# A change to a kernel

A Trainium2 kernel in Tile for eight cores. Each change is traced through the code before it is run; then its result is given, and at the end why.

## The inputs

From the reference program:

~~~python
D_MODEL = 2048
BATCH = 1
SEQ = 512
DEPTH = 1
MIX_WIDTH = D_MODEL
ATTN_WIDTH = MIX_WIDTH // 2
DELTA_WIDTH = MIX_WIDTH - ATTN_WIDTH
ATTN_HEAD_DIM = 64
N_ATTN_HEADS = ATTN_WIDTH // ATTN_HEAD_DIM
N_KV_HEADS = N_ATTN_HEADS // 4
GQA_GROUP = N_ATTN_HEADS // N_KV_HEADS
WINDOW = 128
ATTN_BLOCK = 128
NEG_INF = -1e30
N_BUCKETS = 32
MAX_DISTANCE = 128
DELTA_HEAD_DIM = 128
N_DELTA_HEADS = DELTA_WIDTH // DELTA_HEAD_DIM
CONV_WIDTH = 4
CHUNK = 64
D_FF = 4 * D_MODEL
DN_ALPHA = (2.0 * DEPTH) ** 0.25
DN_BETA = (8.0 * DEPTH) ** -0.25
LN_EPS = 1e-5
RMS_EPS = 1e-6
COL_ATTN_Q = N_ATTN_HEADS * ATTN_HEAD_DIM
COL_ATTN_KV = N_KV_HEADS * ATTN_HEAD_DIM
COL_DELTA_QKV = 3 * DELTA_WIDTH
COL_DELTA_SCALAR = N_DELTA_HEADS
COL_DELTA_Z = DELTA_WIDTH
N_IN_COLS = COL_ATTN_Q + 2 * COL_ATTN_KV + COL_DELTA_QKV + 2 * COL_DELTA_SCALAR + COL_DELTA_Z
kernel_name = "hymba_swa_sink_gdn_deepnorm"
_drawn_inputs = setup_float32
def setup_float32(seed: int = 0) -> dict:
    key = jax.random.key(0)
    ks = jax.random.split(key, 16)
    f32 = jnp.float32
    x = jax.random.normal(ks[0], (BATCH, SEQ, D_MODEL), f32)
    w_in = jax.random.normal(ks[1], (DEPTH, D_MODEL, N_IN_COLS), f32) * D_MODEL ** -0.5
    conv_w = jax.random.normal(ks[2], (DEPTH, CONV_WIDTH, 1, COL_DELTA_QKV), f32) * CONV_WIDTH ** -0.5
    a_log = jnp.log(jax.random.uniform(ks[3], (DEPTH, N_DELTA_HEADS), f32, 1.0, 16.0))
    dt = jnp.exp(jax.random.uniform(ks[4], (DEPTH, N_DELTA_HEADS), f32, math.log(1e-3), math.log(1e-1)))
    dt_bias = dt + jnp.log(-jnp.expm1(-dt))
    delta_norm_w = 1.0 + 0.02 * jax.random.normal(ks[5], (DEPTH, DELTA_HEAD_DIM), f32)
    attn_sinks = 0.5 * jax.random.normal(ks[6], (DEPTH, N_ATTN_HEADS), f32)
    rel_bias = 0.5 * jax.random.normal(ks[7], (N_BUCKETS, N_ATTN_HEADS), f32)
    w_o = jax.random.normal(ks[8], (DEPTH, MIX_WIDTH, D_MODEL), f32) * (MIX_WIDTH ** -0.5 * DN_BETA)
    ln1_g = 1.0 + 0.02 * jax.random.normal(ks[9], (DEPTH, D_MODEL), f32)
    ln1_b = 0.02 * jax.random.normal(ks[10], (DEPTH, D_MODEL), f32)
    w_up = jax.random.normal(ks[11], (DEPTH, D_MODEL, D_FF), f32) * D_MODEL ** -0.5
    w_down = jax.random.normal(ks[12], (DEPTH, D_FF, D_MODEL), f32) * (D_FF ** -0.5 * DN_BETA)
    ln2_g = 1.0 + 0.02 * jax.random.normal(ks[13], (DEPTH, D_MODEL), f32)
    ln2_b = 0.02 * jax.random.normal(ks[14], (DEPTH, D_MODEL), f32)
    return {"x": x, "w_in": w_in, "conv_w": conv_w, "a_log": a_log, "dt_bias": dt_bias,
            "delta_norm_w": delta_norm_w, "attn_sinks": attn_sinks, "rel_bias": rel_bias,
            "w_o": w_o, "ln1_g": ln1_g, "ln1_b": ln1_b, "w_up": w_up, "w_down": w_down,
            "ln2_g": ln2_g, "ln2_b": ln2_b}
def setup_float32(seed=0):
    import zlib
    import numpy as np
    out = dict(_drawn_inputs(seed))
    spreads = {}
    factors = {'delta_norm_w': 8.0,
     'attn_sinks': 32.018,
     'ln1_g': 2.673,
     'ln1_b': 2.728,
     'ln2_g': 7.702,
     'ln2_b': 7.738,
     'rel_bias': 4.371}
    for name, (base, spread) in spreads.items():
        noise = np.random.default_rng([zlib.crc32(name.encode()), seed]).standard_normal(out[name].shape)
        drawn = base * np.exp(spread * noise) if base else spread * noise
        out[name] = __import__('jax').numpy.asarray(drawn.astype(out[name].dtype))
    for name, factor in factors.items():
        out[name] = (out[name] * factor).astype(out[name].dtype)
    return out
def setup_inputs():
    return {k: jnp.asarray(v).astype(jnp.bfloat16) for k, v in setup_float32(0).items()}
~~~

## The kernel

This version passes the check below.

~~~python
import math
import ml_dtypes
import numpy as np
import concourse.bass as bass
from concourse import mybir
AF = mybir.ActivationFunctionType
ALU = mybir.AluOpType
AX = mybir.AxisListType
BF = mybir.dt.bfloat16
F32 = mybir.dt.float32
ALL = ("core_a", "core_b", "hbm")
GROUPS = [list(range(8))]
S = 512
D = 2048
KT = 16
T = 128
NP = S // T
NC = T // 128
ALPHA = 2.0 ** 0.25
LN_EPS = 1e-5
RMS_EPS = 1e-6
def input_shard_spec():
    return {
        "a_log": (None, ALL),
        "dt_bias": (None, ALL),
        "attn_sinks": (None, ALL),
        "rel_bias": (None, ALL),
        "w_o": (None, None, ALL),
        "ln1_g": (None, ALL),
        "ln1_b": (None, ALL),
        "w_up": (None, None, ALL),
        "w_down": (None, ALL, None),
    }
def _bucket(n):
    n = np.maximum(n, 0)
    nf = np.maximum(n, 1).astype(np.float32)
    large = 16 + (np.log(nf / np.float32(16)) / np.float32(math.log(8.0)) * np.float32(16)).astype(np.int32)
    return np.where(n < 16, n, np.minimum(large, 31))
def _consts():
    i = np.arange(128)
    row, col = i[:, None], i[None, :]
    ident = (row == col).astype(np.float32)
    anti = (row == 127 - col).astype(np.float32)
    mats = [ident, anti, np.ones((128, 128), np.float32), np.full((128, 128), 1.0 / 128, np.float32)]
    for a, b in ((0, 1), (1, 3), (3, 5), (5, 7)):
        m = (row // (1 << b) == col // (1 << b)) & (row // (1 << a) < col // (1 << a))
        mats.append(-m.astype(np.float32))
    cb = np.concatenate(mats, axis=1).astype(ml_dtypes.bfloat16)
    tri = (row <= col).astype(np.float32)
    mask_t = np.where(row <= col, 0.0, -1e30).astype(np.float32)
    blk8 = (row // 8 == col // 8) / float(D)
    cf = np.concatenate([tri, mask_t, blk8], axis=1).astype(np.float32)
    oh = np.zeros((33, 384), np.float32)
    for m in range(384):
        dist = 255 - m
        if 0 <= dist < 128:
            oh[int(_bucket(np.array([dist]))[0]), m] = 8.0
        else:
            oh[32, m] = -8e30
    sel = (i[None, :] % 8 == np.arange(8)[:, None]).astype(ml_dtypes.bfloat16)
    return cb, cf, oh.astype(ml_dtypes.bfloat16), sel
def kernel(tc, ins, outs):
    nc = tc.nc
    out = outs[0]
    x = ins["x"][0]
    w_in = ins["w_in"][0].rearrange("(k p) n -> p k n", p=128)
    cb_np, cf_np, oh_np, sel_np = _consts()
    sel_d = nc.inline_tensor(sel_np, "selc")
    cb_d, cf_d, oh_d = nc.inline_tensor(cb_np, "cbc"), nc.inline_tensor(cf_np, "cfc"), nc.inline_tensor(oh_np, "ohc")
    from contextlib import ExitStack
    with ExitStack() as es:
        cp = es.enter_context(tc.sbuf_pool(name="cp", bufs=1))
        wp = es.enter_context(tc.sbuf_pool(name="wp", bufs=2))
        ps = es.enter_context(tc.psum_pool(name="ps", bufs=1))
        ep = es.enter_context(tc.sbuf_pool(name="ep", bufs=1))
        dp = es.enter_context(tc.tile_pool(name="dp", bufs=1, space=bass.MemoryType.DRAM))
        def const(shape, dt, name):
            return cp.tile(shape, dt, name=name)
        single = {"oa"}
        def work(shape, dt, name, bufs=None):
            return wp.tile(shape, dt, name=name, bufs=bufs or (1 if name in single else 2))
        def psum(kind, shape, name, dt=F32):
            return ps.tile(shape, dt, name=name, tag=kind, bufs={"mm": 3, "cv": 1, "dl": 2, "at": 1, "op": 1}[kind])
        last_in = {}
        def chain(ptile, first, last):
            key = id(ptile)
            if key in last_in:
                tc.add_manual_dep(
                    first.ins, last_in[key][1].ins.name,
                    mybir.DependencyInfo(mybir.DependencyClass.NoSync, mybir.DependencyReason.DATA),
                    reason="accumulation groups in one bank run one after another",
                )
            last_in[key] = (ptile, last)
        def group(ptile, out_ap, pairs):
            first = None
            n = len(pairs)
            for j, (l, r) in enumerate(pairs):
                m = nc.tensor.matmul(out_ap, lhsT=l, rhs=r, start=(j == 0), stop=(j == n - 1))
                first = first or m
            chain(ptile, first, m)
        def act(o, i, f, **kw):
            nc.scalar.activation(out=o, in_=i, func=f, **kw)
        def silu(o, e, c):
            act(e, c, AF.Exp, scale=-1.0)
            nc.vector.tensor_scalar(out=e, in0=e, scalar1=1e18, scalar2=None, op0=ALU.min)
            act(e, e, AF.Ln, bias=1.0)
            act(e, e, AF.Exp, scale=-1.0)
            nc.vector.tensor_tensor(out=o, in0=c, in1=e, op=ALU.mult)
        cb = const([128, 8, 128], BF, "cb")
        cf = const([128, 3, 128], F32, "cf")
        ident, anti, ones, ones128 = (cb[:, j, :] for j in range(4))
        tri, mask_t, blk8 = (cf[:, j, :] for j in range(3))
        xT = ep.tile([128, KT, S], BF, name="xT")
        pid = nc.sync.partition_id()
        pid_a = nc.scalar.partition_id()
        pid_v = nc.vector.partition_id()
        def load_x(b):
            t = ep.tile([128, D], BF, name="xtok", tag="xtok", bufs=2)
            nc.sync.dma_start(out=t[:], in_=x[b * 128:(b + 1) * 128, :])
            return t
        def load_w(name, off, width, eng, p):
            t = ep.tile([128, KT, 128], BF, name=name, tag=name, bufs=1)
            eng.dma_start(out=t[:], in_=w_in[:, :, bass.ds(p * width + off, 128)])
            return t
        nc.scalar.preload_act_table_set("natural_log_exp_and_others")
        kvh = nc.sync.snap(pid // 2)
        sy, sc_q, gp = nc.sync, nc.scalar, nc.gpsimd
        cbv = cb_d[:, :].rearrange("p (a b) -> p a b", b=128)
        sy.dma_start(out=cb[:, 0:1, :], in_=cbv[:, 0:1, :])
        xtok = {0: load_x(0)}
        rb = const([33, 2], BF, "rb")
        nc.vector.memset(rb[32:33, :], 1.0)
        gp.dma_start(out=rb[0:32, :], in_=ins["rel_bias"][:, :])
        oh = const([33, 384], BF, "oh")
        gp.dma_start(out=oh[:], in_=oh_d[:, :])
        wab = const([128, KT, 16], BF, "wab")
        sc_q.dma_start(out=wab[:], in_=w_in[:, :, 4608:4624])
        cw_b = const([128, 3, 4], BF, "cw_b")
        for s in range(3):
            sc_q.dma_start(
                out=cw_b[:, s, :],
                in_=ins["conv_w"][0, :, 0, bass.ds(pid_a * 128 + s * 1024, 128)].rearrange("t p -> p t"),
                allow_slow_non_contiguous=True,
            )
        sc_b = const([128, 4], BF, "sc_b")
        gp.dma_start(out=sc_b[:, 0:1], in_=ins["a_log"][:, :].to_broadcast([128, 1]))
        gp.dma_start(out=sc_b[:, 1:2], in_=ins["dt_bias"][:, :].to_broadcast([128, 1]))
        gp.dma_start(out=sc_b[:, 2:4], in_=ins["attn_sinks"][:, :].to_broadcast([128, 2]))
        wk = load_w("wk", 1536 + 1024, 128, sy, pid)
        wq = load_w("wq", 1536, 128, sy, pid)
        wv = load_w("wv", 1536 + 2048, 128, sy, pid)
        sy.dma_start(out=cf[:], in_=cf_d[:, :].rearrange("p (a b) -> p a b", b=128))
        sy.dma_start(out=cb[:, 1:8, :], in_=cbv[:, 1:8, :])
        xtok[1] = load_x(1)
        wtok = ep.tile([128, KT, 66], BF, name="wtok")
        for j in range(2):
            nc.vector.tensor_scalar(
                out=wtok[:, :, 64 + j:65 + j], in0=wab[:, :, bass.ds(pid_v + 8 * j, 1)],
                scalar1=1.0 - 2.0 * j, scalar2=None, op0=ALU.mult,
            )
        wkk = ep.tile([128, KT, 128], BF, name="wkk", tag="wkk", bufs=1)
        sy.dma_start(out=wkk[:, :, 0:64], in_=w_in[:, :, bass.ds(kvh * 64 + 1024, 64)])
        sy.dma_start(out=wtok[:, :, 0:64], in_=w_in[:, :, bass.ds(kvh * 64 + 1280, 64)])
        wqa = load_w("wqa", 0, 128, sy, pid)
        wz = load_w("wz", 4624, 128, sy, pid)
        xtok[2] = load_x(2)
        xtok[3] = load_x(3)
        dn_b = const([128, 1], BF, "dn_b")
        gp.dma_start(out=dn_b[:], in_=ins["delta_norm_w"].rearrange("o p -> p o"), allow_slow_non_contiguous=True)
        l1_b = const([128, 2, 2], BF, "l1_b")
        gp.dma_start(out=l1_b[:, 0, :], in_=ins["ln1_g"][0].rearrange("(c p) -> p c", p=128), allow_slow_non_contiguous=True)
        gp.dma_start(out=l1_b[:, 1, :], in_=ins["ln1_b"][0].rearrange("(c p) -> p c", p=128), allow_slow_non_contiguous=True)
        l2s = const([8, 2, 256], BF, "l2s")
        gp.dma_start(out=l2s[:, 0, :], in_=ins["ln2_g"][0].rearrange("(d f) -> d f", d=8))
        gp.dma_start(out=l2s[:, 1, :], in_=ins["ln2_b"][0].rearrange("(d f) -> d f", d=8))
        sel8 = const([8, 128], BF, "sel8")
        gp.dma_start(out=sel8[:], in_=sel_d[:, :])
        wo = const([128, KT, 256], BF, "wo")
        sy.dma_start(out=wo[:], in_=ins["w_o"][0].rearrange("(k p) n -> p k n", p=128))
        wup = [const([128, 4, 1024], BF, f"wup{q}") for q in range(4)]
        def load_up(q, after=None):
            if after is not None:
                nc.vector.tensor_copy(out=wup[q][0:1, 0, 0:1], in_=after)
            sy.dma_start(out=wup[q][:], in_=ins["w_up"][0, q * 512:(q + 1) * 512, :].rearrange("(k p) n -> p k n", p=128))
        load_up(0)
        p_r = psum("at", [2, 384], "p_r")
        group(p_r, p_r[:], [(rb[:], oh[:])])
        rvec = const([2, 384], BF, "rvec")
        nc.vector.tensor_copy(out=rvec[:], in_=p_r[:])
        brev = const([128, 2, 256], BF, "brev")
        rdram = dp.tile([2, 384], BF, name="rdram")
        nc.scalar.dma_start(out=rdram[:], in_=rvec[:])
        rd_ap = rdram[:]
        nc.scalar.dma_start(
            out=brev[:],
            in_=bass.AP(tensor=rd_ap.tensor, offset=rd_ap.offset, ap=[[1, 128], [384, 2], [1, 256]]),
        )
        nc.gpsimd.tensor_copy(out=wkk[:, :, 64:128], in_=wkk[:, :, 0:64])
        cw = const([128, 3, 4], F32, "cw")
        nc.vector.tensor_copy(out=cw[:], in_=cw_b[:])
        diag = const([128, 3, 4, 128], BF, "diag")
        for s in (1, 0, 2):
            for t in range(4):
                nc.vector.tensor_scalar(out=diag[:, s, t, :], in0=ident, scalar1=cw[:, s, t:t + 1], scalar2=None, op0=ALU.mult)
        sc = const([128, 4], F32, "sc")
        nc.vector.tensor_copy(out=sc[:], in_=sc_b[:])
        nea = const([128, 1], F32, "nea")
        act(nea[:], sc[:, 0:1], AF.Exp)
        nc.vector.tensor_scalar(out=nea[:], in0=nea[:], scalar1=-1.0, scalar2=None, op0=ALU.mult)
        dt0 = const([128, 2], F32, "dt0")
        nc.vector.memset(dt0[:], 0.0)
        nc.vector.tensor_copy(out=dt0[:, 0:1], in_=sc[:, 1:2])
        sink8 = const([128, 2], F32, "sink8")
        nc.vector.tensor_scalar(out=sink8[:], in0=sc[:, 2:4], scalar1=8.0, scalar2=None, op0=ALU.mult)
        dnw = const([128, 1], F32, "dnw")
        nc.vector.tensor_copy(out=dnw[:], in_=dn_b[:])
        l1 = const([128, 2, 2], F32, "l1")
        nc.vector.tensor_copy(out=l1[:], in_=l1_b[:])
        epsr = const([128, 3], F32, "epsr")
        nc.vector.memset(epsr[:, 0:1], RMS_EPS)
        nc.vector.memset(epsr[:, 1:2], 128.0 * RMS_EPS)
        nc.vector.memset(epsr[:, 2:3], LN_EPS)
        avg = const([8, 128], F32, "avg")
        nc.vector.memset(avg[:], 1.0 / D)
        l2 = const([128, 2, 256], F32, "l2")
        p_l2 = psum("at", [128, 512], "p_l2")
        group(p_l2, p_l2[:], [(sel8[:], l2s[:].rearrange("p a f -> p (a f)"))])
        nc.vector.tensor_copy(out=l2[:].rearrange("p a f -> p (a f)"), in_=p_l2[:])
        raw = const([128, 3, 3 + S], BF, "raw")
        nc.vector.memset(raw[:, :, 0:3], 0.0)
        qz = const([128, 2, S], BF, "qz")
        nc.vector.memset(qz[:], 0.0)
        kk = const([128, S], BF, "kk")
        vv = const([128, 4, 2, 64], BF, "vv")
        qkt = const([128, 2, 3, 128], BF, "qkt")
        for j in range(2):
            nc.vector.tensor_copy(out=qkt[:, j, 2, :], in_=ident)
        state = {"s": None, "done": -1}
        arrive = {"x": [3.6, 19.0, 32.0, 33.6], "k": 8.5, "q": 11.5, "v": 14.5, "kk": 20.5, "tv": 22.0, "qa": 25.0, "z": 28.0}
        tasks = []
        clock = {"t": 0.0}
        def spawn(prio, gen, delay=0.0, at=0.0):
            tasks.append([prio, max(clock["t"] + delay, at), gen])
        def run():
            while tasks:
                ready = [t for t in tasks if t[1] <= clock["t"] + 1e-9]
                if not ready:
                    clock["t"] = min(t[1] for t in tasks)
                    continue
                t = min(ready, key=lambda e: e[0])
                try:
                    pe, lat, at = next(t[2])
                except StopIteration:
                    tasks.remove(t)
                    continue
                clock["t"] += pe
                t[1] = max(clock["t"] + lat, at)
        G16 = 1.06
        def inproj(p):
            t0 = p * T
            ts = slice(t0, t0 + T)
            ar = {k: (v if p == 0 else 0.0) for k, v in arrive.items() if k != "x"}
            for hf in range(2):
                pt = psum("mm", [128, 8, 128], "pt_x", BF)
                for j in range(8):
                    k = hf * 8 + j
                    nc.tensor.transpose(pt[:, j, :], xtok[p][:, k * 128:(k + 1) * 128], ident)
                dst = xT[:, hf * 8:(hf + 1) * 8, ts]
                if hf == 0:
                    nc.vector.tensor_copy(out=dst, in_=pt[:])
                    yield 0.53, 0, 0
                else:
                    nc.scalar.copy(out=dst, in_=pt[:])
                    yield 0.53, 1.1, ar["k"]
            pm = psum("mm", [128, 512], "pm_in")
            group(pm, pm[:, T:2 * T], [(wk[:, k, :], xT[:, k, ts]) for k in range(KT)])
            yield G16, 0, 0
            pt = psum("mm", [128, 2], "pm_ab")
            group(pt, pt[:], [(xT[:, k, ts], wtok[:, k, 64:66]) for k in range(KT)])
            u = work([128, 2], F32, "u")
            nc.vector.tensor_tensor(out=u[:], in0=pt[:], in1=dt0[:], op=ALU.add)
            yield 0.4, 0, ar["q"]
            group(pm, pm[:, 0:T], [(wq[:, k, :], xT[:, k, ts]) for k in range(KT)])
            yield G16, 0, ar["v"]
            group(pm, pm[:, 2 * T:3 * T], [(wv[:, k, :], xT[:, k, ts]) for k in range(KT)])
            nc.scalar.copy(out=raw[:, :, 3 + t0:3 + t0 + T], in_=pm[:, 0:3 * T].rearrange("p (s t) -> p s t", s=3))
            R = {"need": 2, "mixT": work([128, 2, T], BF, "mixT")}
            yield G16, 0, ar["kk"]
            spawn(1 + 0.1 * p, delta(p, R, u), 0.5)
            pt = psum("mm", [128, 128], "pm_kk")
            group(pt, pt[:], [(wkk[:, k, :], xT[:, k, ts]) for k in range(KT)])
            nc.scalar.copy(out=kk[:, ts], in_=pt[:])
            yield G16, 0, ar["tv"]
            pt = psum("mm", [128, 64], "pm_v")
            group(pt, pt[:], [(xT[:, k, ts], wtok[:, k, 0:64]) for k in range(KT)])
            nc.vector.tensor_copy(out=vv[:, p, :, :], in_=pt[:].unsqueeze(1).to_broadcast([128, 2, 64]))
            yield 0.53, 0, ar["qa"]
            pt = psum("mm", [128, 128], "pm_qa")
            group(pt, pt[:], [(wqa[:, k, :], xT[:, k, ts]) for k in range(KT)])
            nc.vector.tensor_copy(out=qz[0:64, 0, ts], in_=pt[0:64, :])
            nc.scalar.copy(out=qz[64:128, 1, ts], in_=pt[64:128, :])
            yield G16, 0, ar["z"]
            spawn(2 + 0.1 * p, attention(p, R), 0.6)
            pt = psum("mm", [128, 128], "pm_z")
            group(pt, pt[:], [(wz[:, k, :], xT[:, k, ts]) for k in range(KT)])
            z = work([128, T], BF, "zraw")
            nc.scalar.copy(out=z[:], in_=pt[:])
            R["z"] = z
            yield G16, 0, 0
        def finish_mix(p, R):
            R["need"] -= 1
            if R["need"] == 0:
                spawn(0.01 * p, out_proj(p, R["mixT"]))
        def delta(p, R, u):
            t0 = p * T
            mixT = R["mixT"]
            p_c = psum("cv", [128, 3, T], "p_c")
            for s in (1, 0):
                group(p_c, p_c[:, s, :], [(diag[:, s, t, :], raw[:, s, t0 + t:t0 + t + T]) for t in range(4)])
            group(p_c, p_c[:, 2, :], [(raw[:, 2, t0 + t:t0 + t + 128], diag[:, 2, t, :]) for t in range(4)])
            nu = work([128, 2], F32, "nu")
            nc.vector.scalar_tensor_tensor(out=nu[:], in0=u[:], scalar=-1.0, in1=u[:], op0=ALU.mult, op1=ALU.min)
            act(nu[:], nu[:], AF.Exp)
            act(nu[:], nu[:], AF.Ln, bias=1.0)
            sp = work([128, 2], F32, "sp")
            nc.vector.scalar_tensor_tensor(out=sp[:], in0=u[:], scalar=0.0, in1=nu[:], op0=ALU.max, op1=ALU.add)
            gb = work([128, 128], F32, "gb")
            nc.vector.tensor_scalar(out=gb[:], in0=sp[:, 0:1].to_broadcast([128, 128]), scalar1=nea[:], scalar2=None, op0=ALU.mult)
            beta = work([128, 1], F32, "beta")
            ec = work([128, 3, T], BF, "ec")
            sl = work([128, 3, T], BF, "sl")
            act(ec[:], p_c[:], AF.Exp, scale=-1.0)
            act(beta[:], sp[:, 1:2], AF.Exp, scale=-1.0)
            nc.vector.tensor_scalar(out=ec[:], in0=ec[:], scalar1=1e18, scalar2=None, op0=ALU.min)
            act(ec[:], ec[:], AF.Ln, bias=1.0)
            act(ec[:], ec[:], AF.Exp, scale=-1.0)
            yield 0.8, 0.6, 0
            D = psum("dl", [128, 4, 128], "p_d")
            Df = D[:].rearrange("p a b -> p (a b)")
            group(D, Df[:, 128:129], [(tri, gb[:, 0:1])])
            group(D, Df[:, 0:128], [(gb[:], tri)])
            gc = work([128, 2], F32, "gc")
            nc.vector.tensor_copy(out=gc[:], in_=Df[:, 127:129])
            dts = work([128, 128], F32, "dts")
            nc.vector.scalar_tensor_tensor(out=dts[:], in0=Df[:, 0:128], scalar=gc[:, 1:2], in1=mask_t, op0=ALU.subtract, op1=ALU.add)
            nc.vector.tensor_tensor(out=sl[:], in0=p_c[:], in1=ec[:], op=ALU.mult)
            sq = work([128, 2, T], BF, "sq")
            nc.vector.tensor_tensor(out=sq[:], in0=sl[:, 0:2, :], in1=sl[:, 0:2, :], op=ALU.mult)
            egl = work([128, 2], F32, "egl")
            act(egl[:], gc[:], AF.Exp)
            gl, eg = egl[:, 0:1], egl[:, 1:2]
            egb = work([128, T], BF, "egb")
            act(egb[:], Df[:, 0:128], AF.Exp)
            yield 0.55, 1.7, 0
            p_n = psum("cv", [128, 2, T], "p_n")
            group(p_n, p_n[:], [(ones, sq[:])])
            lnn = work([128, 2, T], F32, "lnn")
            act(lnn[:], p_n[:], AF.Ln, bias=epsr[:, 0:1])
            rn = work([128, 2, T], BF, "rn")
            act(rn[:], lnn[:], AF.Exp, scale=-0.5)
            qk = qkt[:, p % 2, :, :]
            nc.vector.tensor_tensor(out=qk[:, 0:2, :], in0=sl[:, 0:2, :], in1=rn[:], op=ALU.mult)
            qT, kT = qk[:, 0, :], qk[:, 1, :]
            dt_ = work([128, 128], BF, "dt_")
            act(dt_[:], dts[:], AF.Exp)
            yield 0.13, 1.4, 0
            p_k = psum("cv", [128, 3, 128], "p_k")
            group(p_k, p_k[:], [(kT, qk)])
            am = work([128, 128], BF, "am")
            nc.vector.scalar_tensor_tensor(out=am[:], in0=p_k[:, 1, :], scalar=beta[:], in1=dt_[:], op0=ALU.mult, op1=ALU.mult)
            lev = work([128, 4, 128], BF, "lev")
            nc.vector.tensor_tensor(out=lev[:], in0=cb[:, 4:8, :], in1=am[:].unsqueeze(1).to_broadcast([128, 4, 128]), op=ALU.mult)
            Y = work([128, 128], BF, "Y")
            nc.vector.tensor_tensor(out=Y[:], in0=ident, in1=lev[:, 0, :], op=ALU.add)
            kb = work([128, 128], BF, "kb")
            act(kb[:], p_k[:, 2, :], AF.Copy, scale=eg)
            kdl = work([128, 1], F32, "kdl")
            act(kdl[:], gc[:, 1:2], AF.Exp, scale=-1.0, bias=gc[:, 0:1])
            kd = work([128, 128], BF, "kd")
            act(kd[:], p_k[:, 2, :], AF.Copy, scale=kdl[:])
            yield 0.2, 1.2, 0
            group(D, D[:, 0, :], [(Y[:], ident)])
            X = work([128, 128], BF, "X")
            nc.vector.tensor_copy(out=X[:], in_=D[:, 0, :])
            at_ = work([128, 128], BF, "at_")
            nc.vector.tensor_tensor(out=at_[:], in0=p_k[:, 0, :], in1=dt_[:], op=ALU.mult)
            yield 0.07, 0.75, 0
            for l in range(1, 4):
                N = lev[:, l, :]
                group(D, D[:, 1, :], [(N, X[:])])
                group(D, D[:, 2, :], [(X[:], N)])
                P = work([128, 128], BF, "P")
                nc.vector.tensor_copy(out=P[:], in_=D[:, 1, :])
                PT = work([128, 128], BF, "PT")
                nc.scalar.copy(out=PT[:], in_=D[:, 2, :])
                yield 0.13, 0.75, 0
                group(D, D[:, 3, :], [(PT[:], P[:])])
                group(D, D[:, 0, :], [(ident, Y[:]), (P[:], Y[:])])
                Q = work([128, 128], BF, "Q")
                nc.vector.tensor_tensor(out=Q[:], in0=D[:, 3, :], in1=ident, op=ALU.add)
                WT = work([128, 128], BF, "WT")
                nc.scalar.copy(out=WT[:], in_=D[:, 0, :])
                if l == 1:
                    qd = work([128, T], BF, "qd")
                    nc.vector.tensor_tensor(out=qd[:], in0=qT, in1=egb[:], op=ALU.mult)
                yield 0.2, 0.75, 0
                if l < 3:
                    group(D, D[:, 1, :], [(WT[:], Q[:])])
                group(D, D[:, 2, :], [(Q[:], WT[:])])
                if l < 3:
                    X = work([128, 128], BF, "X")
                    nc.vector.tensor_copy(out=X[:], in_=D[:, 1, :])
                Y = work([128, 128], BF, "Y")
                nc.scalar.copy(out=Y[:], in_=D[:, 2, :])
                yield 0.13, 0.75, 0
            while state["done"] < p - 1 or "z" not in R:
                yield 0, 0.3, 0
            st = state["s"]
            prs = [(Y[:], sl[:, 2, :])]
            if st is not None:
                group(D, D[:, 0, :], [(kb[:], Y[:])])
                wT = work([128, 128], BF, "wT")
                act(wT[:], D[:, 0, :], AF.Copy, scale=-1.0)
                prs.append((wT[:], st[:]))
                yield 0.07, 0.6, 0
            group(D, D[:, 3, :], prs)
            vn = work([128, 128], BF, "vn")
            nc.vector.tensor_scalar(out=vn[:], in0=D[:, 3, :], scalar1=beta[:], scalar2=None, op0=ALU.mult)
            ez = work([128, T], BF, "ez")
            zs = work([128, T], BF, "zs")
            zg = work([128, T], BF, "zg")
            silu(zs[:], ez[:], R["z"][:])
            nc.vector.tensor_scalar(out=zg[:], in0=zs[:], scalar1=dnw[:], scalar2=None, op0=ALU.mult)
            yield 0.13, 0.6, 0
            prs = [(vn[:], at_[:])]
            if st is not None:
                prs.insert(0, (st[:], qd[:]))
            po = D[:, 2, :]
            group(D, po, prs)
            if p < NP - 1:
                group(D, D[:, 1, :], [(kd[:], vn[:])])
                sn = work([128, 128], BF, "sn", bufs=3)
                if st is None:
                    nc.vector.tensor_copy(out=sn[:], in_=D[:, 1, :])
                else:
                    nc.vector.scalar_tensor_tensor(out=sn[:], in0=st[:], scalar=gl, in1=D[:, 1, :], op0=ALU.mult, op1=ALU.add)
                state["s"] = sn
            state["done"] = p
            so = work([128, T], BF, "so")
            act(so[:], po, AF.Square)
            yield 0.2, 0.6, 0
            group(D, D[:, 0, :], [(ones128, so[:])])
            lno = work([128, T], F32, "lno")
            act(lno[:], D[:, 0, :], AF.Ln, bias=epsr[:, 1:2])
            ro = work([128, T], BF, "ro")
            act(ro[:], lno[:], AF.Exp, scale=-0.5)
            gate = work([128, T], BF, "gate")
            nc.vector.tensor_tensor(out=gate[:], in0=ro[:], in1=zg[:], op=ALU.mult)
            nc.vector.tensor_tensor(out=mixT[:, 1, :], in0=po, in1=gate[:], op=ALU.mult)
            yield 0.07, 1.2, 0
            finish_mix(p, R)
        def attention(b, R):
            mixT = R["mixT"]
            k0 = 128 if b == 0 else 0
            p_l = psum("at", [128, 2, 256], "p_l")
            for h in range(2):
                group(p_l, p_l[:, h, k0:256], [
                    (anti, brev[:, h, k0:256]),
                    (qz[:, h, b * 128:(b + 1) * 128], kk[:, b * 128 - 128 + k0:(b + 1) * 128]),
                ])
            mx = work([128, 2], F32, "mx")
            nc.vector.tensor_reduce(out=mx[:], in_=p_l[:, :, k0:256], axis=AX.X, op=ALU.max)
            nm = work([128, 2], F32, "nm")
            nc.vector.tensor_tensor(out=nm[:], in0=mx[:], in1=sink8[:], op=ALU.max)
            nc.vector.tensor_scalar(out=nm[:], in0=nm[:], scalar1=-0.125, scalar2=None, op0=ALU.mult)
            pe = work([128, 2, 256], BF, "pe")
            rs = work([128, 2], F32, "rs")
            for h in range(2):
                act(pe[:, h, k0:256], p_l[:, h, k0:256], AF.Exp, scale=0.125, bias=nm[:, h:h + 1], accum_out=rs[:, h:h + 1])
            es_ = work([128, 2], F32, "es_")
            nc.vector.tensor_tensor(out=es_[:], in0=sc[:, 2:4], in1=nm[:], op=ALU.add)
            act(es_[:], es_[:], AF.Exp)
            nc.vector.tensor_tensor(out=rs[:], in0=rs[:], in1=es_[:], op=ALU.add)
            nc.vector.reciprocal(out=rs[:], in_=rs[:])
            dr = work([128, 2, 128], BF, "dr")
            for h in range(2):
                nc.vector.tensor_scalar(out=dr[:, h, :], in0=ident, scalar1=rs[:, h:h + 1], scalar2=None, op0=ALU.mult)
            yield 0.5, 3.6, 0
            halves = [1] if b == 0 else [0, 1]
            p_p = psum("at", [128, 2, 2, 128], "p_p")
            for j in halves:
                for h in range(2):
                    group(p_p, p_p[:, j, h, :], [(pe[:, h, j * 128:(j + 1) * 128], dr[:, h, :])])
            pt = work([128, 2, 2, 128], BF, "pt")
            for j in halves:
                if j == 1:
                    nc.vector.tensor_copy(out=pt[:, j], in_=p_p[:, j])
                else:
                    nc.scalar.copy(out=pt[:, j], in_=p_p[:, j])
            yield 0.27, 0.8, 0
            p_av = psum("at", [128, 2, 128], "p_av")
            group(p_av, p_av[:], [(vv[:, b - 1 + j, :, :], pt[:, j, :, :]) for j in halves])
            nc.scalar.copy(out=mixT[0:64, 0, :], in_=p_av[0:64, 0, :])
            nc.vector.tensor_copy(out=mixT[64:128, 0, :], in_=p_av[64:128, 1, :])
            yield 0.27, 0.6, 0
            finish_mix(b, R)
        def spread(dst, src, pattern, kind="repeat", stream=None, **kw):
            reads = [src] if kind == "reduce" else []
            with tc.collective(replica_groups=GROUPS, shared_outs=[dst], shared_ins=reads, sems=1, stream=stream) as cc:
                (r,) = cc.sems
                inc = cc.remote_dma_broadcast_einops(dst, src, remote_sem=r, **{kind: pattern}, **kw)
                cc.wait_inc(r, inc, acquire=[dst], acquire_for_writing=reads)
        def out_proj(p, mixT):
            ts = slice(p * T, (p + 1) * T)
            sm = f"o{p % 2}"
            mixA = work([128, 8, 2, T], BF, "mixA")
            spread(mixA[:], mixT[:], "R p c t -> S p R c t", stream=sm)
            if p == 0:
                load_up(1)
                for q in (2, 3):
                    load_up(q, mixT[0:1, 1, 0:1])
            yield 0, 3.0, 0
            p_y = psum("op", [128, 512], "p_yo")
            p_yv = p_y[:, 0:256].rearrange("p (c t) -> p c t", c=2)
            for c in range(2):
                group(p_y, p_yv[:, c, :], [
                    (wo[:, kind * 8 + r, c * 128:(c + 1) * 128], mixA[:, r, kind, :]) for kind in range(2) for r in range(8)
                ])
            y = work([128, 2, T], F32, "y")
            nc.vector.scalar_tensor_tensor(out=y[:], in0=xT[:, bass.ds(pid_v * 2, 2), ts], scalar=ALPHA, in1=p_yv, op0=ALU.mult, op1=ALU.add)
            yb = work([128, 2, 2, T], BF, "yb")
            act(yb[:, 1], y[:], AF.Square)
            nc.vector.tensor_copy(out=yb[:, 0], in_=y[:])
            yield 2.2, 1.0, 0
            group(p_y, p_y[:, 256:512].rearrange("p (j t) -> p j t", j=2), [(ones, yb[:, :, c, :]) for c in range(2)])
            st = work([1, 2 * T], F32, "st")
            nc.vector.tensor_copy(out=st[:], in_=p_y[0:1, 256:512])
            sta = work([8, 2 * T], F32, "sta")
            spread(sta[:], st[:], "R p f -> S (R p) f", stream=sm)
            yield 0.27, 2.4, 0
            p_mu = psum("op", [128, 2, T], "p_mu")
            group(p_mu, p_mu[:].rearrange("p j t -> p (j t)"), [(avg[:], sta[:])])
            mu = work([128, T], F32, "mu")
            nc.vector.tensor_copy(out=mu[:], in_=p_mu[:, 0, :])
            m2 = work([128, T], F32, "m2")
            act(m2[:], p_mu[:, 0, :], AF.Square)
            var = work([128, T], F32, "var")
            nc.vector.tensor_tensor(out=var[:], in0=p_mu[:, 1, :], in1=m2[:], op=ALU.subtract)
            nc.vector.tensor_tensor(out=y[:], in0=y[:], in1=mu[:].unsqueeze(1).to_broadcast([128, 2, T]), op=ALU.subtract)
            act(var[:], var[:], AF.Ln, bias=epsr[:, 2:3])
            rstd = work([128, T], F32, "rstd")
            act(rstd[:], var[:], AF.Exp, scale=-0.5)
            nc.vector.tensor_tensor(out=y[:], in0=y[:], in1=rstd[:].unsqueeze(1).to_broadcast([128, 2, T]), op=ALU.mult)
            x1 = work([128, 2, T], BF, "x1")
            for c in range(2):
                nc.vector.tensor_scalar(out=x1[:, c, :], in0=y[:, c, :], scalar1=l1[:, 0, c:c + 1], scalar2=l1[:, 1, c:c + 1], op0=ALU.mult, op1=ALU.add)
            x1A = work([128, 8, 2, T], BF, "x1A", bufs=3)
            spread(x1A[:], x1[:], "R p c t -> S p R c t", stream=sm)
            spawn(4 + 0.1 * p, mlp(p, x1A), 5.3)
            yield 0.55, 0, 0
        wdn = []
        def load_down():
            for f, tag in enumerate(("wk", "wq", "wv", "wkk", "wqa", "wz", "xtok", "xtok")):
                t = ep.tile([128, 2048], BF, name=f"wdn{f}", tag=tag, bufs=2 if tag == "xtok" else 1)
                nc.sync.dma_start(out=t[:], in_=ins["w_down"][0, f * 128:(f + 1) * 128, :])
                wdn.append(t)
        def mlp(p, x1A):
            if p == 0:
                load_down()
            xs = work([128, 2, 16, 8], BF, "xs")
            nc.vector.tensor_copy(out=xs[:], in_=x1A[:, :, :, bass.ds(pid_v * 16, 16)].rearrange("p r c t -> p c t r"))
            hT = work([128, 8, T], BF, "hT")
            for f2 in range(4):
                pu = psum("mm", [128, 2, T], "pu")
                for j in range(2):
                    f = f2 * 2 + j
                    group(pu, pu[:, j, :], [(wup[k // 4][:, k % 4, f * 128:(f + 1) * 128], x1A[:, k // 2, k % 2, :]) for k in range(KT)])
                    if j:
                        rl = work([128, 2, T], BF, "rl")
                        act(rl[:], pu[:], AF.Relu)
                        nc.vector.tensor_tensor(out=hT[:, f - 1:f + 1, :], in0=rl[:], in1=rl[:], op=ALU.mult)
                    yield G16, 0, 0
            sm = f"b{p % 2}"
            zz = work([128, 8, 256], BF, "zz")
            for n in range(4):
                pd = psum("mm", [128, 512], "pd")
                group(pd, pd[:], [(hT[:, f, :], wdn[f][:, n * 512:(n + 1) * 512]) for f in range(8)])
                dst = zz[:, 2 * n:2 * n + 2, :].rearrange("p a b -> p (a b)")
                if n % 2:
                    nc.vector.tensor_copy(out=dst, in_=pd[:])
                else:
                    nc.scalar.copy(out=dst, in_=pd[:])
                yield 2.1, 0, 0
            zr = work([128, 256], BF, "zr")
            spread(zr[:], zz[:], "R (S t) d f -> S (t d) f", "reduce", stream=sm, op=ALU.add, sizes={"t": 16})
            yield 0, 6.5, 0
            p_x1 = psum("at", [128, 2, 128], "p_x1", BF)
            for j in range(2):
                nc.tensor.transpose(p_x1[:, j, :], xs[:, j].rearrange("p t r -> p (t r)"), ident)
            x1t = work([128, 256], BF, "x1t")
            nc.scalar.copy(out=x1t[:], in_=p_x1[:].rearrange("p a b -> p (a b)"))
            y2 = work([128, 256], F32, "y2")
            st2 = work([128, 2], F32, "st2")
            nc.vector.scalar_tensor_tensor(out=y2[:], in0=x1t[:], scalar=ALPHA, in1=zr[:], op0=ALU.mult, op1=ALU.add, accum_out=st2[:, 0:1])
            junk = work([128, 256], BF, "junk")
            act(junk[:], y2[:], AF.Square, accum_out=st2[:, 1:2])
            yield 0.14, 2.2, 0
            ms = psum("at", [128, 2], "p_ms")
            group(ms, ms[:], [(blk8, st2[:])])
            v2 = work([128, 1], F32, "v2")
            mm_ = work([128, 1], F32, "mm_")
            nc.vector.tensor_copy(out=mm_[:], in_=ms[:, 0:1])
            nc.vector.tensor_tensor(out=v2[:], in0=mm_[:], in1=mm_[:], op=ALU.mult)
            nc.vector.tensor_tensor(out=v2[:], in0=ms[:, 1:2], in1=v2[:], op=ALU.subtract)
            act(v2[:], v2[:], AF.Ln, bias=epsr[:, 2:3])
            r2 = work([128, 1], F32, "r2")
            act(r2[:], v2[:], AF.Exp, scale=-0.5)
            nc.vector.tensor_scalar(out=y2[:], in0=y2[:], scalar1=mm_[:], scalar2=r2[:], op0=ALU.subtract, op1=ALU.mult)
            nc.vector.tensor_tensor(out=y2[:], in0=y2[:], in1=l2[:, 0, :], op=ALU.mult)
            ob = work([128, 256], BF, "ob")
            nc.vector.tensor_tensor(out=ob[:], in0=y2[:], in1=l2[:, 1, :], op=ALU.add)
            oa = work([128, 8, 256], BF, "oa")
            spread(oa[:], ob[:], "R (t d) f -> S (R t) d f", stream=sm, sizes={"t": 16})
            nc.sync.dma_start(out=out[0, p * 128:(p + 1) * 128, :], in_=oa[:].rearrange("p r f -> p (r f)"))
            yield 0, 0, 0
        with tc.manual_schedule(engines={mybir.EngineType.PE}):
            for p in range(NP):
                spawn(3 + 0.1 * p, inproj(p), at=arrive["x"][p])
            run()
~~~

## The check

Each version is built for the chip and then run in the instruction-level simulator with its race detector on. The run must end, and the outputs must be finite and agree with the reference within bounds. A version can fail by a data race, a semaphore race, a deadlock, NaN or inf, wrong values, a read of memory that it has not written, or a refusal by the build. The simulator fills memory that was never written with NaN and refuses most reads of bytes that still belong to an earlier tile. Tile gives a tile its slot at its first write; tiles of one tag take their slots in the order in which the code first writes them, while other ready work may be reordered; a deadlock over slots is found when the kernel is built.

## Change 1, to the kernel above

~~~diff
--- before.py
+++ after.py
@@ -48,7 +48,7 @@
     cb = np.concatenate(mats, axis=1).astype(ml_dtypes.bfloat16)
     tri = (row <= col).astype(np.float32)
     mask_t = np.where(row <= col, 0.0, -1e30).astype(np.float32)
-    blk8 = (row // 8 == col // 8) / float(D)
+    blk8 = (row % 16 == col % 16) / float(D)
     cf = np.concatenate([tri, mask_t, blk8], axis=1).astype(np.float32)
     oh = np.zeros((33, 384), np.float32)
     for m in range(384):
@@ -57,7 +57,7 @@
             oh[int(_bucket(np.array([dist]))[0]), m] = 8.0
         else:
             oh[32, m] = -8e30
-    sel = (i[None, :] % 8 == np.arange(8)[:, None]).astype(ml_dtypes.bfloat16)
+    sel = (i[None, :] // 16 == np.arange(8)[:, None]).astype(ml_dtypes.bfloat16)
     return cb, cf, oh.astype(ml_dtypes.bfloat16), sel
 def kernel(tc, ins, outs):
     nc = tc.nc
@@ -127,7 +127,7 @@
         sy, sc_q, gp = nc.sync, nc.scalar, nc.gpsimd
         cbv = cb_d[:, :].rearrange("p (a b) -> p a b", b=128)
         sy.dma_start(out=cb[:, 0:1, :], in_=cbv[:, 0:1, :])
-        xtok = {0: load_x(0)}
+        xtok = {0: load_x(0), 1: load_x(1)}
         rb = const([33, 2], BF, "rb")
         nc.vector.memset(rb[32:33, :], 1.0)
         gp.dma_start(out=rb[0:32, :], in_=ins["rel_bias"][:, :])
@@ -147,11 +147,12 @@
         gp.dma_start(out=sc_b[:, 1:2], in_=ins["dt_bias"][:, :].to_broadcast([128, 1]))
         gp.dma_start(out=sc_b[:, 2:4], in_=ins["attn_sinks"][:, :].to_broadcast([128, 2]))
         wk = load_w("wk", 1536 + 1024, 128, sy, pid)
+        xtok[2] = load_x(2)
         wq = load_w("wq", 1536, 128, sy, pid)
+        xtok[3] = load_x(3)
         wv = load_w("wv", 1536 + 2048, 128, sy, pid)
         sy.dma_start(out=cf[:], in_=cf_d[:, :].rearrange("p (a b) -> p a b", b=128))
         sy.dma_start(out=cb[:, 1:8, :], in_=cbv[:, 1:8, :])
-        xtok[1] = load_x(1)
         wtok = ep.tile([128, KT, 66], BF, name="wtok")
         for j in range(2):
             nc.vector.tensor_scalar(
@@ -163,8 +164,6 @@
         sy.dma_start(out=wtok[:, :, 0:64], in_=w_in[:, :, bass.ds(kvh * 64 + 1280, 64)])
         wqa = load_w("wqa", 0, 128, sy, pid)
         wz = load_w("wz", 4624, 128, sy, pid)
-        xtok[2] = load_x(2)
-        xtok[3] = load_x(3)
         dn_b = const([128, 1], BF, "dn_b")
         gp.dma_start(out=dn_b[:], in_=ins["delta_norm_w"].rearrange("o p -> p o"), allow_slow_non_contiguous=True)
         l1_b = const([128, 2, 2], BF, "l1_b")
@@ -222,21 +221,18 @@
         nc.vector.memset(epsr[:, 2:3], LN_EPS)
         avg = const([8, 128], F32, "avg")
         nc.vector.memset(avg[:], 1.0 / D)
-        l2 = const([128, 2, 256], F32, "l2")
-        p_l2 = psum("at", [128, 512], "p_l2")
-        group(p_l2, p_l2[:], [(sel8[:], l2s[:].rearrange("p a f -> p (a f)"))])
-        nc.vector.tensor_copy(out=l2[:].rearrange("p a f -> p (a f)"), in_=p_l2[:])
         raw = const([128, 3, 3 + S], BF, "raw")
         nc.vector.memset(raw[:, :, 0:3], 0.0)
         qz = const([128, 2, S], BF, "qz")
         nc.vector.memset(qz[:], 0.0)
         kk = const([128, S], BF, "kk")
         vv = const([128, 4, 2, 64], BF, "vv")
+        l2 = const([128, 2, 256], F32, "l2")
         qkt = const([128, 2, 3, 128], BF, "qkt")
         for j in range(2):
             nc.vector.tensor_copy(out=qkt[:, j, 2, :], in_=ident)
         state = {"s": None, "done": -1}
-        arrive = {"x": [3.6, 19.0, 32.0, 33.6], "k": 8.5, "q": 11.5, "v": 14.5, "kk": 20.5, "tv": 22.0, "qa": 25.0, "z": 28.0}
+        arrive = {"x": [5.1, 6.7, 11.2, 15.7], "k": 9.6, "q": 14.1, "v": 18.6, "kk": 22.0, "tv": 23.4, "qa": 26.3, "z": 29.2}
         tasks = []
         clock = {"t": 0.0}
         def spawn(prio, gen, delay=0.0, at=0.0):
@@ -259,7 +255,7 @@
         def inproj(p):
             t0 = p * T
             ts = slice(t0, t0 + T)
-            ar = {k: (v if p == 0 else 0.0) for k, v in arrive.items() if k != "x"}
+            ar = arrive
             for hf in range(2):
                 pt = psum("mm", [128, 8, 128], "pt_x", BF)
                 for j in range(8):
@@ -272,29 +268,43 @@
                 else:
                     nc.scalar.copy(out=dst, in_=pt[:])
                     yield 0.53, 1.1, ar["k"]
-            pm = psum("mm", [128, 512], "pm_in")
-            group(pm, pm[:, T:2 * T], [(wk[:, k, :], xT[:, k, ts]) for k in range(KT)])
-            yield G16, 0, 0
-            pt = psum("mm", [128, 2], "pm_ab")
-            group(pt, pt[:], [(xT[:, k, ts], wtok[:, k, 64:66]) for k in range(KT)])
-            u = work([128, 2], F32, "u")
-            nc.vector.tensor_tensor(out=u[:], in0=pt[:], in1=dt0[:], op=ALU.add)
-            yield 0.4, 0, ar["q"]
-            group(pm, pm[:, 0:T], [(wq[:, k, :], xT[:, k, ts]) for k in range(KT)])
-            yield G16, 0, ar["v"]
-            group(pm, pm[:, 2 * T:3 * T], [(wv[:, k, :], xT[:, k, ts]) for k in range(KT)])
-            nc.scalar.copy(out=raw[:, :, 3 + t0:3 + t0 + T], in_=pm[:, 0:3 * T].rearrange("p (s t) -> p s t", s=3))
-            R = {"need": 2, "mixT": work([128, 2, T], BF, "mixT")}
-            yield G16, 0, ar["kk"]
-            spawn(1 + 0.1 * p, delta(p, R, u), 0.5)
+            for sl_, w, nxt in ((1, wk, "q"), (0, wq, "v"), (2, wv, "kk")):
+                pm = psum("mm", [128, T], "pm_in")
+                group(pm, pm[:], [(w[:, k, :], xT[:, k, ts]) for k in range(KT)])
+                ev = nc.vector.tensor_copy if sl_ == 0 else nc.scalar.copy
+                ev(out=raw[:, sl_, 3 + t0:3 + t0 + T], in_=pm[:])
+                if sl_ == 1:
+                    yield G16, 0, 0
+                    u = work([128, 2], F32, "u")
+                    if p == 0:
+                        pt = psum("mm", [128, 2], "pm_ab")
+                        group(pt, pt[:], [(xT[:, k, ts], wtok[:, k, 64:66]) for k in range(KT)])
+                        nc.vector.tensor_tensor(out=u[:], in0=pt[:], in1=dt0[:], op=ALU.add)
+                        yield 0.4, 0, ar["q"]
+                    continue
+                if sl_ == 2:
+                    R = {"need": 2, "mixT": work([128, 2, T], BF, "mixT")}
+                    if p == 0:
+                        spawn(1, delta(p, R, u), G16 + 0.5)
+                    else:
+                        yield G16, 0, arrive["tv"]
+                        pt = psum("mm", [128, 66], "pm_v")
+                        group(pt, pt[:], [(xT[:, k, ts], wtok[:, k, :]) for k in range(KT)])
+                        nc.vector.tensor_tensor(out=u[:], in0=pt[:, 64:66], in1=dt0[:], op=ALU.add)
+                        nc.vector.tensor_copy(out=vv[:, p, :, :], in_=pt[:, 0:64].unsqueeze(1).to_broadcast([128, 2, 64]))
+                        spawn(1 + 0.1 * p, delta(p, R, u), 0.8)
+                        yield 0.55, 0, 0
+                        continue
+                yield G16, 0, ar[nxt]
             pt = psum("mm", [128, 128], "pm_kk")
             group(pt, pt[:], [(wkk[:, k, :], xT[:, k, ts]) for k in range(KT)])
             nc.scalar.copy(out=kk[:, ts], in_=pt[:])
             yield G16, 0, ar["tv"]
-            pt = psum("mm", [128, 64], "pm_v")
-            group(pt, pt[:], [(xT[:, k, ts], wtok[:, k, 0:64]) for k in range(KT)])
-            nc.vector.tensor_copy(out=vv[:, p, :, :], in_=pt[:].unsqueeze(1).to_broadcast([128, 2, 64]))
-            yield 0.53, 0, ar["qa"]
+            if p == 0:
+                pt = psum("mm", [128, 64], "pm_v")
+                group(pt, pt[:], [(xT[:, k, ts], wtok[:, k, 0:64]) for k in range(KT)])
+                nc.vector.tensor_copy(out=vv[:, p, :, :], in_=pt[:].unsqueeze(1).to_broadcast([128, 2, 64]))
+                yield 0.53, 0, ar["qa"]
             pt = psum("mm", [128, 128], "pm_qa")
             group(pt, pt[:], [(wqa[:, k, :], xT[:, k, ts]) for k in range(KT)])
             nc.vector.tensor_copy(out=qz[0:64, 0, ts], in_=pt[0:64, :])
@@ -567,8 +577,11 @@
         def mlp(p, x1A):
             if p == 0:
                 load_down()
-            xs = work([128, 2, 16, 8], BF, "xs")
-            nc.vector.tensor_copy(out=xs[:], in_=x1A[:, :, :, bass.ds(pid_v * 16, 16)].rearrange("p r c t -> p c t r"))
+                p_l2 = psum("at", [128, 512], "p_l2")
+                group(p_l2, p_l2[:], [(sel8[:], l2s[:].rearrange("p a f -> p (a f)"))])
+                nc.vector.tensor_copy(out=l2[:].rearrange("p a f -> p (a f)"), in_=p_l2[:])
+            xs = work([128, 2, 8, 16], BF, "xs")
+            nc.vector.tensor_copy(out=xs[:], in_=x1A[:, :, :, bass.ds(pid_v * 16, 16)].rearrange("p r c t -> p c r t"))
             hT = work([128, 8, T], BF, "hT")
             for f2 in range(4):
                 pu = psum("mm", [128, 2, T], "pu")
@@ -582,21 +595,28 @@
                     yield G16, 0, 0
             sm = f"b{p % 2}"
             zz = work([128, 8, 256], BF, "zz")
+            zr = work([128, 256], BF, "zr")
+            parts = 4 if p == NP - 1 else 1
             for n in range(4):
                 pd = psum("mm", [128, 512], "pd")
                 group(pd, pd[:], [(hT[:, f, :], wdn[f][:, n * 512:(n + 1) * 512]) for f in range(8)])
                 dst = zz[:, 2 * n:2 * n + 2, :].rearrange("p a b -> p (a b)")
-                if n % 2:
+                if n % 2 == 0 or n == 3 and parts > 1:
+                    nc.scalar.copy(out=dst, in_=pd[:])
+                else:
                     nc.vector.tensor_copy(out=dst, in_=pd[:])
-                else:
-                    nc.scalar.copy(out=dst, in_=pd[:])
+                if (n + 1) % (4 // parts) == 0:
+                    w = 8 // parts
+                    d0 = 2 * n + 2 - w
+                    spread(
+                        zr[d0 * 16:(d0 + w) * 16, :], zz[:, d0:d0 + w, :], "R (S t) d f -> S (d t) f", "reduce",
+                        stream=f"q{n}" if parts > 1 else sm, op=ALU.add, sizes={"t": 16},
+                    )
                 yield 2.1, 0, 0
-            zr = work([128, 256], BF, "zr")
-            spread(zr[:], zz[:], "R (S t) d f -> S (t d) f", "reduce", stream=sm, op=ALU.add, sizes={"t": 16})
-            yield 0, 6.5, 0
+            yield 0, 9.0, 0
             p_x1 = psum("at", [128, 2, 128], "p_x1", BF)
             for j in range(2):
-                nc.tensor.transpose(p_x1[:, j, :], xs[:, j].rearrange("p t r -> p (t r)"), ident)
+                nc.tensor.transpose(p_x1[:, j, :], xs[:, j].rearrange("p r t -> p (r t)"), ident)
             x1t = work([128, 256], BF, "x1t")
             nc.scalar.copy(out=x1t[:], in_=p_x1[:].rearrange("p a b -> p (a b)"))
             y2 = work([128, 256], F32, "y2")
@@ -604,7 +624,7 @@
             nc.vector.scalar_tensor_tensor(out=y2[:], in0=x1t[:], scalar=ALPHA, in1=zr[:], op0=ALU.mult, op1=ALU.add, accum_out=st2[:, 0:1])
             junk = work([128, 256], BF, "junk")
             act(junk[:], y2[:], AF.Square, accum_out=st2[:, 1:2])
-            yield 0.14, 2.2, 0
+            yield 0.14, 2.0, 0
             ms = psum("at", [128, 2], "p_ms")
             group(ms, ms[:], [(blk8, st2[:])])
             v2 = work([128, 1], F32, "v2")
@@ -620,7 +640,7 @@
             ob = work([128, 256], BF, "ob")
             nc.vector.tensor_tensor(out=ob[:], in0=y2[:], in1=l2[:, 1, :], op=ALU.add)
             oa = work([128, 8, 256], BF, "oa")
-            spread(oa[:], ob[:], "R (t d) f -> S (R t) d f", stream=sm, sizes={"t": 16})
+            spread(oa[:], ob[:], "R (d t) f -> S (R t) d f", stream=sm, sizes={"t": 16})
             nc.sync.dma_start(out=out[0, p * 128:(p + 1) * 128, :], in_=oa[:].rearrange("p r f -> p (r f)"))
             yield 0, 0, 0
         with tc.manual_schedule(engines={mybir.EngineType.PE}):
~~~

### Trace

1. The hunks, in order:
 - `blk8` changes to `row % 16 == col % 16`; `sel` changes to `i // 16`.
 - Loads of `xtok` (tag `xtok`, 2 slots) move forward on the sync queue.
 - `p_l2` and the write of `l2` move from set-up into `mlp(0)`.
 - `arrive` is retuned: x = 5.1, 6.7, 11.2, 15.7; `ar = arrive` for all p.
 - `inproj`: one `pm_in` tile (tag `mm`, 3 banks) per projection; for p > 0 a fused 66-column `pm_v` that also gives `u`, then the spawn of `delta`.
 - `mlp`: `xs` becomes [128, 2, 8, 16]; the reduce is cut into four for p = 3, on streams `q0`..`q3`; delays change.
 - The final spread reads `"R (d t) f"`.

2. Layout. Reduce output partition is d*16+t. The residual is transposed from `"p (r t)"`, so its partition is r*16+t, with feature r*256 + j*128 + p: r plays d. Sums for one token t must run over partitions equal mod 16, which is the new `blk8`. Scale row d must reach partitions 16d..16d+15, which is `i // 16`. The output unpacks `(d t)`. All five places agree.

3. Split reduce, p = 3: `parts` = 4, w = 2, d0 = 0, 2, 4, 6; partitions 0-31, 32-63, 64-95, 96-127 of `zr` are all written before `y2` reads. For p < 3, the condition holds only at n = 3, with w = 8 and d0 = 0. Coverage is complete.

4. `l2`: is it written before its read? `mlp(0)` writes it at its head, and each read is at the tail of an `mlp`. `load_down` in the same branch already needs `mlp(0)` first. The operands `sel8` and `l2s` are loaded in set-up. Closed.

5. `xtok` loads: x2 takes the slot of x0 and x3 that of x1. PE order puts the transposes of p = 0 at 5.1 and of p = 1 at 6.7, both before any group on `wk`, `wq` or `wv`. A load of `wq` behind x2 therefore waits only for transposes that need nothing later. No cycle here.

6. `pm_v` for p > 0: columns 64:66 are `u`, 0:64 are `vv`; `wtok` is [128, KT, 66], whole by then. `kk(p)` is traced before `attention(p)` is spawned. Shapes are sound.

7. PE order. PE is under `tc.manual_schedule`, and its instructions are emitted by `run()`, so PE runs in the order that the clock model gives. The tag `dl` has 2 banks, and each `delta` holds one tile `D` from its second stage to its last (`group(D, D[:, 0, :], [(ones128, so[:])])` and the later read of `po`). Question: do three deltas overlap now? Before, x2 was at 32.0, which kept p = 2 behind. `run()` by hand, with I = inproj, D = delta, A = attention:
 - 5.1 I0 transposes to 6.16, next 9.6. 6.7 I1 transposes to 7.76, next 9.6.
 - 9.6 I0 k, ab to 11.06, next 14.1. I1 k, q to 13.18, next 18.6.
 - I2 transposes to 14.24, next 15.34. I0 q to 15.30, next 18.6.
 - 15.34 I2 k, q to 17.46, next 18.6. I3 transposes to 18.52, next 19.62.
 - 18.6 I0 v to 19.66, D0 spawned for 20.16, I0 next 22.0. I1 v to 20.72, next 23.4.

8. Continued:
 - 20.72 D0 stage 1 to 21.52, next 22.12. I2 v to 22.58, next 23.4.
 - 22.58 D0 stage 2 to 23.13 (takes the first `dl` bank), next 24.83.
 - I0 kk to 24.19, tv to 24.72, next 26.3. I1 `pm_v` to 25.27, D1 spawned for 25.52.
 - D0 stage 3 to 25.40, next 26.80. I1 kk to 26.46. D1 stage 1 to 27.26, next 27.86.
 - D0 stage 4 to 27.46, next 28.66. I0 qa to 28.52.
 - D1 stage 2 to 29.07 (second `dl` bank), next 30.77.
 - D0 stage 5 to 29.14, next 29.89. I1 qa to 30.20. D0 l=1 first to 30.33, next 31.08. I0 z to 31.39.
 - D0 l=1 second to 31.59, next 32.34. D1 stage 3 to 31.72, next 33.12. A0 to 32.22. I1 z to 33.28.
 - D0 l=1 third to 33.41, next 34.16. D1 stage 4 to 33.61, next 34.81. A1 to 34.11.

9. Continued: I1 ends; I2 has been ready since 23.4.
 - 34.11 I2 `pm_v` to 34.66, `spawn(1 + 0.1 * p, delta(p, R, u), 0.8)` sets D2 for 34.91, priority 1.2.
 - D0 l=2 first to 34.79, next 35.54. I2 kk to 35.85. D0 l=2 second to 36.05, next 36.80. D1 stage 5 to 36.12, next 36.87.
 - D2 stage 1 to 36.92, next 37.52.
 - D0 l=2 third to 37.05, next 37.80. D1 l=1 first to 37.18, next 37.93. A0 to 37.45. I2 qa to 38.51.
 - D0 l=3 first to 38.64, next 39.39. D1 l=1 second to 38.84, next 39.59.
 - 38.84: D2 is ready (37.52) and ranks above attention and inproj, so its stage 2 is emitted: `D = psum("dl", ...)`, `group(D, Df[:, 128:129], [(tri, gb[:, 0:1])])`.

10. The first write of the third `dl` tile now sits on PE before D0's l=3 second and third steps, its `vn` group, its `po` group and its `ones128` group. D(0) is released only after those; D(1) has even more left. The third tile needs one of the two banks, so PE waits at D2's group for work queued behind it on PE. Nothing on another engine can free either bank. This is a cycle.

11. Could a slip in the clock remove it? D0 has five PE steps left at 38.84, with delays of about 0.75, 0.75, 0.6 and 0.6 between them, so its last group comes near 42 or later, while D2's stage 2 is ready at 37.52. The gap is over 4 µs of model time. The only gate in `delta`, `while state["done"] < p - 1`, stands after the level loop and does not hold back stage 2.

12. The `cv` bank (one slot): p_k of D0 (27.26) needs p_c of D1 released, whose last reader is the `sl` product traced at 28.52. That reader is a vector operation needing only `ec`, so it can go ahead of unready vector work. No cycle of its own.

13. Weighing: layouts, coverage, `l2` and the `xtok` slots hold. The retuned arrivals and `ar = arrive` let p = 2 reach `delta` while delta 0 and delta 1 both hold their banks. Given the fixed PE order this is certain rather than timing-dependent, and it is met when slots are assigned, before any value is computed. What remains open is how strictly the manual schedule holds PE to emission order; its body is not shown. The forecast is a deadlock over the `dl` slots, found at build.

Verdict before the run: it deadlocks (chance of passing: 10 in 100).

### Result

The version deadlocked.

~~~text
concourse.bass_interp.DeadlockException: Deadlock detected!
Tile wdn0_1648 (needed by I-1649, InstDMACopy from kernel.py::575) is waiting for a slot of tag 'wk' of pool 'ep' (bufs=1); all of that tag's slots are held by wk_138.
Tile wdn1_1650 (needed by I-1651, InstDMACopy from kernel.py::575) is waiting for a slot of tag 'wq' of pool 'ep' (bufs=1); all of that tag's slots are held by wq_142.
Tile wdn2_1652 (needed by I-1653, InstDMACopy from kernel.py::575) is waiting for a slot of tag 'wv' of pool 'ep' (bufs=1); all of that tag's slots are held by wv_146.
Tile wdn3_1654 (needed by I-1655, InstDMACopy from kernel.py::575) is waiting for a slot of tag 'wkk' of pool 'ep' (bufs=1); all of that tag's slots are held by wkk_153.
Tile wdn4_1656 (needed by I-1657, InstDMACopy from kernel.py::575) is waiting for a slot of tag 'wqa' of pool 'ep' (bufs=1); all of that tag's slots are held by wqa_156.
Tile wdn5_1658 (needed by I-1659, InstDMACopy from kernel.py::575) is waiting for a slot of tag 'wz' of pool 'ep' (bufs=1); all of that tag's slots are held by wz_158.
Tile beta_926 (needed by I-930, InstActivation from kernel.py::102) is waiting for a slot of tag 'beta' (without tag= or offset=, a tile's tag is its name) of pool 'wp' (bufs=2); all of that tag's slots are held by beta_501, beta_645.
Tile p_d_985 (needed by I-986, InstMatmult from kernel.py::98) is waiting for a slot of tag 'dl' of pool 'ps' (bufs=2); all of that tag's slots are held by p_d_528, p_d_686.
Tile sl_928 (needed by I-992, InstTensorTensor from kernel.py::356) is waiting for a slot of tag 'sl' (without tag= or offset=, a tile's tag is its name) of pool 'wp' (bufs=2); all of that tag's slots are held by sl_503, sl_647.
If the tiles on a line above must be live at the same time, raise bufs= for their tag or give some of them another tag.
Core 0, ins I-987, InstMatmult from kernel.py::98 deadlocked waiting for instruction I-986, InstMatmult from kernel.py::98 to start in instruction I-987
[cut]
~~~

## Trying a fix

Steps 9 and 10 found it: p_d_985 is delta 2's `D`, needed by I-986, while p_d_528 and p_d_686 belong to deltas 0 and 1. beta_926 and sl_928 also lack slots. A repair must hold delta 2 before its first stage, since all three tags have two slots.

~~~diff
--- before.py
+++ after.py
@@ -325,4 +325,6 @@
             t0 = p * T
             mixT = R["mixT"]
+            while state["done"] < p - 2:
+                yield 0, 0.3, 0
             p_c = psum("cv", [128, 3, T], "p_c")
             for s in (1, 0):
~~~

Delta p now starts only after the `po` group of delta p - 2. That older delta ranks first and becomes ready for its `ones128` group before the newcomer can reach its `dl` tile, so two banks suffice. The held `wk` to `wz` slots then free. The new order could interleave `out_proj` calls over the single `op` bank, or `mixT` slots; a hand count of the clock keeps both in order. Collectives of the split reduce remain untested. Chance of passing: 82 in 100.

The patched version passed the check.

The run confirms that the gate alone lets the version build and pass; it was not run on a chip. It cures the fault and keeps every hunk of the change. It gives up the overlap of stage 1 of `delta` p with what `delta` p - 2 still has to emit up to `po`. "must hold delta 2 before its first stage" is more than the run shows: `D` is first written in the second stage, and a gate there is another place, not run.

## Why change 1 failed

A tile takes its slot at its first write, and PE runs in the order in which `run()` emits its groups, so a group that waits for a slot must not stand ahead of the groups that free it. The first half comes from the check's text, the second from `tc.manual_schedule`, and the message and the passing patch bear both out. In the passing kernel the same two banks sufficed, protected by x arriving at 19.0, 32.0 and 33.6. `ar = arrive` adds waits to the later blocks, but these do not hold the third back long enough. The `wdn` lines are likely consequences: the weights are not released while later projections wait behind the stopped PE.

On a chip. The build stops while the instructions are being ordered, so no program exists and nothing reaches a chip.

The trace in hindsight. Steps 7 to 10 decided it, and they hold. Step 10's "Nothing on another engine can free either bank" holds too, since both deltas still have PE groups to come. The doubt in step 13 about how strictly PE keeps emission order is settled by the message. Step 13 is wrong to count `ar = arrive` among what lets the third block reach `delta` so early: for p > 0 that line only adds waits, and the earlier x times do it. The trace did not look at `beta` and `sl`, two slots each: the third `beta` is first written in stage 1 of the third `delta`, before `D`, and the third `sl` in stage 2, shortly after the first write of `D`. Step 12 weighed `p_k` of D0 and did not ask about the `sl` slot of the third delta. In the patched version the two slots of `u`, `mixT` and `zraw` sufficed as they stood.

To carry over. When arrival times or delays that order a manually scheduled engine are retuned, replay the schedule and count how many generators hold a tile of each tag at once, against that tag's slots, for PSUM and SBUF tags alike. A count above the slots is a deadlock only where the waiting work stands ahead of work that must run to free a slot; otherwise it is a wait.
